# A change to a kernel

A Trainium2 kernel in raw Bass for eight cores. Each change is traced through the code before it is run; then its result is given, and at the end why.

## The inputs

From the reference program:

~~~python
D_MODEL = 1024
BATCH = 1
SEQ = 1024
DEPTH = 1
DEC_BATCH = 8
DEC_SEQ = 1
PAST_LEN = 8192
PAGE_SIZE = 128
MIX_WIDTH = D_MODEL
MLSTM_WIDTH = MIX_WIDTH // 2
N_MLSTM_HEADS = 4
MLSTM_HEAD_DIM = MLSTM_WIDTH // N_MLSTM_HEADS
POOL_WIDTH = MIX_WIDTH - MLSTM_WIDTH
POOL_WINDOWS = (2, 4, 8, 16)
N_POOL_GROUPS = len(POOL_WINDOWS)
POOL_GROUP_DIM = POOL_WIDTH // N_POOL_GROUPS
POOL_BUF = max(POOL_WINDOWS) - 1
D_FF = -(-8 * D_MODEL // (3 * 256)) * 256
CHUNK = 128
IN_COLS = 4 * MLSTM_WIDTH + 2 * N_MLSTM_HEADS + POOL_WIDTH
EPS = 1e-6
kernel_name = "hymba_mlstm_multiscale_pool_decoder_step"
_drawn_inputs = setup_inputs
def setup_inputs(seed: int = 0) -> dict:
    key = jax.random.key(seed)
    ks = jax.random.split(key, 20)
    H, dh = N_MLSTM_HEADS, MLSTM_HEAD_DIM
    nrm = jax.random.normal
    f32 = jnp.float32
    b_i = 0.1 * nrm(ks[6], (DEPTH, H), f32)
    b_f = 3.0 + 0.5 * nrm(ks[7], (DEPTH, H), f32)
    return {
        "x_prompt": nrm(ks[0], (BATCH, SEQ, D_MODEL), f32),
        "x_sample": nrm(ks[1], (DEC_BATCH, DEC_SEQ, D_MODEL), f32),
        "state_mlstm_C": 0.05 * nrm(ks[2], (DEPTH, DEC_BATCH, H, dh, dh), f32),
        "state_mlstm_n": 0.5 * nrm(ks[3], (DEPTH, DEC_BATCH, H, dh), f32),
        "state_mlstm_m": nrm(ks[4], (DEPTH, DEC_BATCH, H), f32),
        "state_pool_buf": nrm(ks[5], (DEPTH, DEC_BATCH, POOL_BUF, POOL_WIDTH), f32),
        "g_mix": 1.0 + 0.05 * nrm(ks[8], (DEPTH, D_MODEL), f32),
        "w_in": nrm(ks[9], (DEPTH, D_MODEL, IN_COLS), f32) * D_MODEL ** -0.5,
        "b_gate": jnp.concatenate([b_i, b_f], axis=-1),
        "g_head": 1.0 + 0.05 * nrm(ks[10], (DEPTH, MLSTM_WIDTH), f32),
        "w_pool": nrm(ks[11], (DEPTH, N_POOL_GROUPS, POOL_GROUP_DIM, POOL_GROUP_DIM), f32) * POOL_GROUP_DIM ** -0.5,
        "pool_scale": 1.0 + 0.1 * nrm(ks[12], (DEPTH, POOL_WIDTH), f32),
        "w_out": nrm(ks[13], (DEPTH, MIX_WIDTH, D_MODEL), f32) * MIX_WIDTH ** -0.5,
        "g_ffn": 1.0 + 0.05 * nrm(ks[14], (DEPTH, D_MODEL), f32),
        "w_gate": nrm(ks[15], (DEPTH, D_MODEL, D_FF), f32) * D_MODEL ** -0.5,
        "w_up": nrm(ks[16], (DEPTH, D_MODEL, D_FF), f32) * D_MODEL ** -0.5,
        "w_down": nrm(ks[17], (DEPTH, D_FF, D_MODEL), f32) * D_FF ** -0.5,
        "g_final": 1.0 + 0.05 * nrm(ks[18], (D_MODEL,), f32),
    }
def setup_inputs(seed=0):
    import zlib
    import numpy as np
    out = dict(_drawn_inputs(seed))
    spreads = {}
    factors = {'g_head': 3.222}
    for name, (base, spread) in spreads.items():
        noise = np.random.default_rng([zlib.crc32(name.encode()), seed]).standard_normal(out[name].shape)
        drawn = base * np.exp(spread * noise) if base else spread * noise
        out[name] = __import__('jax').numpy.asarray(drawn.astype(out[name].dtype))
    for name, factor in factors.items():
        out[name] = (out[name] * factor).astype(out[name].dtype)
    return out
~~~

## The kernel

This version passes the check below. Parts that the changes do not touch are left out, as marked.

~~~python
from contextlib import ExitStack
import numpy as np
import concourse.bass as bass
import concourse.mybir as mybir
F32 = mybir.dt.float32
F32R = mybir.dt.float32r
ACT = mybir.ActivationFunctionType
ALU = mybir.AluOpType
AX = mybir.AxisListType
NCORES = 8
P = 128
T, D = 1024, 1024
KT = D // P
H = G = 4
W = H * P
BUF = 15
WINDOWS = (2, 4, 8, 16)
FT = 2816 // P
# ... lines 19 to 21 left out
E = BUF + P + 1
N = P + 1
C0 = E - N
SAMPLE = N - 1
CHUNK = slice(0, P)
EPS = 1e-6
# ... lines 28 to 33 left out
    out, at = {}, 0
# ... lines 35 to 39 left out
CONST, NCONST = spans(CONST_COLS)
J_KV, J_Q = 0, KT
J_U = J_Q + H
J_O = J_U + G
# ... lines 44 to 56 stand in the diff
UNITS = 4 * H
STEPS = {
    "pool_set": "ones_set*2 half_set rows_zeroed first_lo*4 ubuf_first own_xn_lo",
    "pool_second": "v_tok_one s_decayed win1 win2 win3 win4 h_rstd s_rstd",
# ... lines 61 to 67 stand in the diff
    "dve_decode_gates": "s_f s_m s_args*3 s_diag",
    "dve_chunk": "v_by_tok s_k_out k_by_channel cols_out s_bc state_before exponent gend_out q_scaled weighed wv_out",
# ... lines 70 to 81 stand in the diff
    def inp(name, shape):
        return nc.dram_tensor(name, shape, F32, kind="ExternalInput").ap()
    def outp(name, shape):
        return nc.dram_tensor(name, shape, F32, kind="ExternalOutput").ap()
    x_own_d = inp("x_own", [P, KT, E])
    x_hist_d = inp("x_hist", [HT, P, KT, P])
    x_rows_d = inp("x_rows", [HT, P, D])
    vecs_d = inp("vecs", [P, NVEC])
    consts_d = inp("consts", [P, NCONST])
    w_kv_d = inp("w_kv", [KT, P, KV])
    w_g_d = inp("w_g", [P, KT, 2 * H])
    w_quo_d = inp("w_quo", [3 * H, P, KT, P])
# ... lines 94 to 102 stand in the diff
    C_s_d = outp("C_s", [P, H, P])
    n_s_d = outp("n_s", [P, H])
    m_s_d = outp("m_s", [H, 1])
    buf_s_d = outp("buf_s", [P, G, BUF])
    rows_d = nc.dram_tensor("rows_between", [H, 2, P], F32).ap()
    base = nc.sbuf_base + (-nc.sbuf_base) % 32
    at = [base]
    def place(name, shape, dt=F32):
        size = 4
        for n in shape[1:]:
            size *= n
        t = nc.alloc_sbuf_tensor_at(name, shape, dt, offset=at[0])
        at[0] += size + (-size) % 32
        return t
    vecs = place("vecs_sb", [P, NVEC])
    consts = place("consts_sb", [P, NCONST])
    ones = place("ones", [P, P])
    eps = place("eps", [P, 1])
    warm = place("warm", [P, 1])
    half = place("half", [P, H])
    x_own = place("x_own_sb", [P, KT, E])
# ... lines 124 to 150 left out
    m_row = place("m_row", [H, P])
    ib_row = place("ib_row", [H, P])
    em_row = place("em_row", [H, P])
# ... lines 154 to 159 stand in the diff
    s_bc = place("s_bc", [P, 3, H])
    s_col = place("s_col", [P, 12, H])
    ubuf = place("ubuf", [P, G, BUF + 1])
# ... lines 163 to 170 left out
    k_hist = place("k_hist", [P, HT, W])
    v_hist = place("v_hist", [P, HT, H, P + 1])
    sq = place("sq", [P, KT * E])
    assert at[0] <= nc.sbuf_top, (at[0], nc.sbuf_top)
    at[0] = kv_at
# ... lines 176 to 188 stand in the diff
    C_s = place("C_s_sb", [P, H, P])
    rg_all = nc.alloc_sbuf_tensor_at("rg_all", [P, H, 2, P], F32, offset=at[0])
    sum_a = place("sum_a", [P, G, E])
    sum_b = place("sum_b", [P, G, E])
    means = place("means", [P, G, N])
    mix = place("mix", [P, KT, N])
    xn2 = place("xn2", [P, KT, N])
    gu = place("gu", [P, 2, 2, N])
# ... lines 197 to 215 stand in the diff
    def vec(name, n=None):
        c = vecs[:, VEC[name]]
        return c if n is None else c[:, n:n + 1]
    def rows(name, first, n):
        return vecs[first:first + n, VEC[name]]
    ident = consts[:, CONST["ident"]]
    before = consts[:, CONST["before"]]
# ... lines 223 to 228 left out
    with ExitStack() as ctx:
        def sem(name):
            return ctx.enter_context(nc.semaphore(name))
        ps = ctx.enter_context(nc.psum_tensor("ps", [P, 8, 512], F32))
        ev, step_value = {}, {}
        for stage, names in STEPS.items():
            counter, value = sem(stage), 0
# ... lines 236 to 240 left out
        def at(name, nth=0):
            return ev[name], step_value[name][nth - 1]
        vecs_in, consts_in, x_own_in, wg_in, C_in = (sem(n) for n in ("vecs_in", "consts_in", "x_own_in", "wg_in", "C_in"))
        xh_in = [sem(f"xh_in{i}") for i in range(3)]
        first_in = [[sem(f"first_in{j}_{i}") for i in range(len(FIRST_K))] for j in range(2)]
        ring_in = [sem(f"ring_in{i}") for i in range(NSLOT)]
        half_in = sem("half_in")
        stored = sem("stored")
        rows_out, rows_in = sem("rows_written"), sem("rows_in")
        xh_hi, xh_lo, row_ssq = (sem(n) for n in ("xh_hi", "xh_lo", "row_ssq"))
        rows_at = [sem(f"row_in{i}") for i in range(2)]
        w_hi, w_lo = sem("w_hi"), sem("w_lo")
        kv_done, g_evac, k_evac, v_evac, wv_pool, wv_dve = (sem(n) for n in (
# ... lines 254 to 265 stand in the diff
            if j < J_POOL:
                return unit_done, U_Q + j - J_Q + 1
            if j == J_POOL:
# ... lines 269 to 287 stand in the diff
        def fill(j):
            if j < J_MORE:
                return j // NRING + 1
            rounds, i = divmod(NRING + j - J_MORE, NSLOT)
            return rounds + (J_MORE // NRING if i < NRING else 1)
        def chunk_in(j):
            return ring_in[slot(j)], 16 * fill(j)
        def raw_chunk(j):
            return slots[slot(j)][:, 0:KV if j < J_Q else chunk_dims(j) * P]
        def own_values(t):
            return t.rearrange("p (a c) -> p a c", a=2)[:, :, 0:W // 2]
        def by_tile(t):
            return t.rearrange("p h j -> p j h")
        def hist_bank(j):
            return 3 * (j % 2)
# ... lines 303 to 308 stand in the diff
            return UNIT_BANK[n]
        def unit_cols(n):
            return E if U_U <= n < U_O else N
        def own(n):
            return x_own[:, n, C0:E]
        K_BANK, V_BANK, WORK_BANK = 3, 4, 2
        UNIT_BANK = (5,) + (4, 3) * (U_POOL // 2 - 1) + (4, 7, 2, 3, 4)
        GU_BANK = (0, 2, 4)
        OUT_BANK = (7, 2, 3, 4) * 2
# ... lines 318 to 320 left out
        GATES_AT = 4
        ROWS_IN = (0, 1) * (HT // 2 - 1) + (0, 1, 1)
        OWN_BREAKS = (3, 5, 6)
# ... lines 324 to 330 stand in the diff
            def load_hist(j):
                if j >= 3:
                    sp.wait_ge(xh_lo, j - 2)
                ks = slice(REST_K if j < 2 else 0, KT)
                sp.dma_start(xh_raw[:, j % 3, ks], x_hist_d[j, :, ks]).then_inc(xh_in[j % 3], 16)
            def load_first(j, piece):
                ks = slice(*FIRST_K[piece])
                sp.dma_start(xh_raw[:, j, ks], x_hist_d[j, :, ks]).then_inc(first_in[j][piece], 16)
            def load_rows(j):
                if j == 1:
                    sp.wait_ge(*at("own_ssq"))
                elif j:
                    sp.wait_ge(row_ssq, j if j == HT - 1 else j - 1)
                sp.dma_start(x_rows[ROWS_IN[j]], x_rows_d[j]).then_inc(rows_at[ROWS_IN[j]], 16)
            def source(j):
                if j < J_Q:
                    return w_kv_d[j]
                if j < J_POOL:
                    return w_quo_d[j - J_Q].rearrange("p k n -> p (k n)")
                if j == J_POOL:
# ... lines 351 to 361 stand in the diff
                    for phase_end in FIRST_MORE[j]:
                        sp.wait_ge(*phase_end)
                elif before_ >= 0 and not J_MORE <= j < J_MORE + sum(NMORE):
                    sp.wait_ge(*chunk_used(before_))
                sp.dma_start(raw_chunk(j), source(j)).then_inc(ring_in[slot(j)], 16)
            n_out = [0]
            def store(dst, src):
                sp.dma_start(dst, src).then_inc(stored, 16)
                n_out[0] += 16
            load_first(0, 0)
            sp.dma_start(vecs[:], vecs_d).then_inc(vecs_in, 16)
# ... lines 373 to 383 left out
            sp.dma_start(wg_raw[:], w_g_d).then_inc(wg_in, 16)
            sp.dma_start(x_own[:], x_own_d).then_inc(x_own_in, 16)
            sp.dma_start(consts[:], consts_d).then_inc(consts_in, 16)
# ... lines 387 to 394 left out
            sp.wait_ge(kv_done, HT + 1)
            sp.dma_start(C_s[:], C_d).then_inc(C_in, 16)
            for j in range(J_MORE, J_POOL + NSLOT):
                load_chunk(j)
            sp.wait_ge(*at("state_after"))
            store(C_end_d, C_st[:])
            with nc.allow_non_contiguous_dma(reason="a few words per row"):
                sp.wait_ge(*at("m_scan"))
                store(m_end_d, m_row[:, P - 1:P])
                sp.wait_ge(unit_evac, U_O)
                store(u_end_d, u_fm[:, :, P:P + BUF])
                sp.wait_ge(*at("s_m"))
                store(m_s_d, s_row[:, 1:2])
                sp.wait_ge(*at("ubuf_first"))
                sp.wait_ge(*at("ubuf_last"))
                store(buf_s_d, ubuf[:, :, 1:BUF + 1])
                sp.wait_ge(*at("s_n"))
                store(n_s_d, s_col[:, 2, :])
# ... lines 413 to 423 stand in the diff
            pool.memset(eps[:], EPS).then_inc(ev["ones_set"], 1)
            pool.memset(ones[:], 1.0).then_inc(ev["ones_set"], 1)
            pool.memset(half[:], -0.5).then_inc(ev["half_set"], 1)
            pool.memset(wg_row[:].bitcast(F32), 0.0).then_inc(ev["rows_zeroed"], 1)
            def hist_lo(j):
                pool.wait_ge(xh_hi, j + 1)
                ks = slice(REST_K if j < 2 else 0, KT)
                pool.tensor_tensor(xh_mov[j % 3][:, 1, ks], xh_raw[:, j % 3, ks], xh_mov[j % 3][:, 0, ks].bitcast(F32),
                                   ALU.subtract).then_inc(xh_lo, 1)
# ... lines 433 to 440 left out
            pool.tensor_copy(ubuf[:, :, 0:BUF], vec("buf").rearrange("p (g t) -> p g t", g=G)).then_inc(ev["ubuf_first"], 1)
# ... lines 442 to 475 left out
            def add_squares(made, total, added):
                for n in range(1, KT - 1):
                    pool.wait_ge(made, n + 1)
                    if n > 1:
# ... lines 480 to 486 stand in the diff
                parts = (slice(0, W), slice(W, KV)) if j == 0 else (slice(0, KV),)
                for cols_ in parts:
                    if cols_ == parts[-1]:
                        act.wait_ge(*chunk_in(j))
                    act.activation(kv_hi[:, j, cols_], raw_chunk(j)[:, cols_], ACT.Copy, scale=vec("g_mix", j)).then_inc(w_hi, 1)
            def hist_hi(j):
# ... lines 493 to 495 left out
                ks = slice(REST_K if j < 2 else 0, KT)
                act.activation(xh_mov[j % 3][:, 0, ks], xh_raw[:, j % 3, ks], ACT.Copy).then_inc(xh_hi, 1)
            def first_hi(j, piece):
                act.wait_ge(first_in[j][piece], 16)
                ks = slice(*FIRST_K[piece])
                act.activation(xh_mov[j][:, 0, ks], xh_raw[:, j, ks], ACT.Copy).then_inc(ev["first_hi"], 1)
            def row_squares(j):
                act.wait_ge(rows_at[ROWS_IN[j]], 16 * ROWS_IN[:j + 1].count(ROWS_IN[j]))
                act.activation(x_rows[ROWS_IN[j]], x_rows[ROWS_IN[j]], ACT.Square, accum_out=hist_ssq[:, j:j + 1]).then_inc(row_ssq, 1)
            def hist_keys(j):
                act.wait_ge(kv_done, j + 1)
                act.activation(k_hist[:, j], ps[:, hist_bank(j), :], ACT.Copy).then_inc(k_evac, 1)
            act.dma_start(raw_chunk(0)[:, 0:W], w_kv_d[0, :, 0:W]).then_inc(half_in, 16)
            act.dma_start(raw_chunk(0)[:, W:KV], w_kv_d[0, :, W:KV]).then_inc(ring_in[0], 16)
            act.wait_ge(*at("ones_set"))
            act.activation(warm[:], eps[:], ACT.Sqrt).then_inc(ev["tables"], 1)
# ... lines 512 to 571 left out
            act.activation(gabs[:], gabs[:], ACT.Exp, scale=-1.0).then_inc(ev["f_exp"], 1)
            act.wait_ge(*at("f_exp"))
            act.activation(gabs[:], gabs[:], ACT.Ln, bias=ones[:, 0:1]).then_inc(ev["f_ln"], 1)
# ... lines 575 to 577 left out
            act.activation(rg_row[:, 1, :], rg_row[:, 0, :], ACT.Exp, bias=top[:, 1:2]).then_inc(ev["g_row"], 1)
            act.activation(em_row[:], m_row[:], ACT.Exp, scale=-1.0).then_inc(ev["em_row"], 1)
            act.wait_ge(kv_done, HT + 1)
            act.wait_ge(*at("g_row"))
# ... lines 582 to 592 left out
            act.activation(h_sq[:], h_tok[:], ACT.Square).then_inc(ev["h_squared"], 1)
            for n in range(U_O, U_POOL):
                act.wait_ge(unit_done, n + 1)
                act.activation(o_fm[:, n - U_O, :], ps[:, unit_bank(n), 0:N], ACT.Sigmoid).then_inc(o_evac, 1)
            for n in range(U_POOL, UNITS):
                act.wait_ge(unit_done, n + 1)
                act.activation(mix[:, H + n - U_POOL, :], ps[:, unit_bank(n), 0:N], ACT.Copy, scale=vec("pool_scale", n - U_POOL))\
                   .then_inc(pool_evac, 1)
            for n in range(KT):
# ... lines 602 to 624 stand in the diff
                for i, cols_ in enumerate((slice(0, W), slice(W, KV)) if j == 0 else (slice(0, KV),)):
                    dve.wait_ge(w_hi, i + 1 if j == 0 else j + 2)
                    dve.scalar_tensor_tensor(out=kv_lo[:, j, cols_], in0=raw_chunk(j)[:, cols_], scalar=vec("g_mix", j),
                                             in1=kv_hi[:, j, cols_].bitcast(F32), op0=ALU.mult, op1=ALU.subtract)\
# ... lines 629 to 632 left out
            def across(row, n):
                p, t = row.shape
                return row.rearrange("p (a t) -> p a t", a=1).to_broadcast([p, n, t])
            def unit(n):
                bank = ps[:, unit_bank(n), 0:unit_cols(n)]
                dve.wait_ge(unit_done, n + 1)
                if n < U_U:
                    ins = dve.tensor_copy(q_fm[:, n - U_Q, :], bank)
                else:
                    ins = dve.tensor_copy(u_fm[:, n - U_U, :], bank)
                ins.then_inc(unit_evac, 1)
            def hist_gates(j):
                dve.wait_ge(kv_done, j + 1)
                dve.tensor_copy(ghist[:, j, :].rearrange("p (a h) -> p a h", a=2), hist_vg(j)[:, :, W // 2:VG]).then_inc(g_evac, 1)
            def hist_values(j):
                dve.wait_ge(kv_done, j + 1)
                dve.tensor_copy(v_hist[:, j, :, 0:P].rearrange("p (a h) t -> p a h t", a=2),
                                hist_vg(j)[:, :, 0:W // 2].rearrange("p a (h t) -> p a h t", t=P)).then_inc(v_evac, 1)
            def sample_product(k):
                xs = hn[:, k, E - 1:E]
                if k == 0:
                    dve.wait_ge(*at("own_hn"))
                    dve.wait_ge(*at("own_xn_lo"))
                    ins = dve.tensor_scalar(s_acc[:], raw_chunk(k), xs, None, ALU.mult)
                else:
                    dve.wait_ge(s_added, k)
                    ins = dve.scalar_tensor_tensor(out=s_acc[:], in0=raw_chunk(k), scalar=xs, in1=s_acc[:], op0=ALU.mult,
# ... lines 660 to 800 left out
            for h in range(H):
                ins = dve.scalar_tensor_tensor(out=wt[:, h, :], in0=rg_all[:, h, 0, :], scalar=cols[:, 0, h:h + 1],
# ... lines 803 to 866 left out
            dve.tensor_tensor(C_s[:], C_s[:], s_kv[:], ALU.add).then_inc(ev["s_C"], 1)
# ... lines 868 to 873 left out
            dve.reciprocal(s_col[:, 5, :], s_col[:, 4, :]).then_inc(ev["s_den_inv"], 1)
# ... lines 875 to 882 left out
            dve.tensor_tensor(o_fm[:], o_fm[:], along(vec("g_head"), N), ALU.mult).then_inc(ev["o_gated"], 1)
            dve.wait_ge(*at("outer_own"))
            for h in range(H):
                ins = dve.scalar_tensor_tensor(out=C_st[:, h, :], in0=C_st[:, h, :], scalar=small[:, 5, h:h + 1],
                                               in1=nv[:, h // 2, h % 2, :], op0=ALU.mult, op1=ALU.add)
            ins.then_inc(ev["state_after"], 1)
            dve.wait_ge(*at("s_ssq"))
            dve.tensor_scalar(s_col[:, 8, :], ps[:, 6, 0:H], 1.0 / P, EPS, ALU.mult, ALU.add).then_inc(ev["s_mean"], 1)
            dve.wait_ge(*at("h_turned"))
# ... lines 892 to 895 left out
            dve.tensor_tensor(s_col[:, 10, :], s_col[:, 6, :], s_col[:, 9, :], ALU.mult).then_inc(ev["s_hn"], 1)
            dve.wait_ge(*at("s_hn"))
            dve.tensor_tensor(mix[:, 0:H, SAMPLE], s_col[:, 10, :], o_fm[:, :, SAMPLE], ALU.mult).then_inc(ev["s_mixed"], 1)
# ... lines 899 to 926 stand in the diff
                w = weights(j)
                for i, k in enumerate(ks):
                    ins = pe.matmul(out, w[:, i, :], mov(k), start=begin and i == 0, stop=end and i == len(ks) - 1)
                return ins
            def own_gates():
# ... lines 932 to 934 left out
                for k in range(KT):
                    ins = pe.matmul(out, wg_row[:, k, :], xn_mov[:, k], start=k == 0, stop=k == KT - 1)
                ins.then_inc(ev["gates_done"], 1)
# ... lines 938 to 946 left out
            def own_unit(n):
# ... lines 948 to 952 left out
                pe.wait_ge(*chunk_in(j))
                if n == U_Q:
                    pe.wait_ge(*at("own_hn"))
                plain(ps[:, unit_bank(n), 0:c], j, lambda k: hn[:, k, E - c:E], range(KT)).then_inc(unit_done, 1)
            def tokens(j, x, k):
                return xn_mov[:, k, x, CHUNK] if j == HT else xh_mov[j % 3][:, x, k, :]
# ... lines 959 to 966 left out
            def kv_tokens(tiles, ks, begin=True, end=True):
                terms = ((0, kv_hi), (1, kv_hi), (0, kv_lo))
                for i, k in enumerate(ks):
                    first, last = begin and i == 0, end and i == len(ks) - 1
                    if tiles == (0, 1) and k == 0:
                        order = [(j, x, w) for x, w in terms for j in tiles]
                    else:
                        order = [(j, x, w) for j in tiles for x, w in terms]
                    for j, x, w in order:
# ... lines 976 to 994 left out
                        for part, (out, c) in enumerate(kv_parts(j)):
                            if j == 0 and k == 0 and not x and part < 2:
                                pe.wait_ge(w_lo if w is kv_lo else w_hi, part + 1)
                            ins = pe.matmul(out, tokens(j, x, k), c(w[:, k]), start=first and head, stop=last and w is kv_lo)
# ... lines 999 to 1034 left out
            for h in range(H):
                ins = pe.matmul(ps[:, 6, h:h + 1], s_acc[:, h * P:(h + 1) * P], ones[:, 0:1], start=True, stop=True)
# ... lines 1037 to 1040 left out
            for h in range(H):
                ins = pe.transpose(ps[:, WORK_BANK, h * P:(h + 1) * P], k_tok[:, h, :], ident)
# ... lines 1043 to 1047 left out
            for q, row in enumerate((ib_row, em_row)):
                ins = pe.transpose(ps[:, 6, q * H:(q + 1) * H], row[:], ident[0:H, 0:H])
# ... lines 1050 to 1060 left out
            for h in range(H):
                for j in range(HT):
                    ins = pe.matmul(nv[:, h // 2, h % 2, :], k_hist[:, j, h * P:(h + 1) * P], v_hist[:, j, h, :],
# ... lines 1064 to 1067 left out
            for h in range(H):
                ins = pe.matmul(ps[:, 7, h * P:(h + 1) * P], k_fm[:, h, CHUNK], q_fm[:, h, CHUNK], start=True, stop=True)
# ... lines 1070 to 1077 left out
            for h in range(H):
                pe.matmul(nv[:, h // 2, h % 2, :], pt[:, h, :], v_tok[:, h, :], start=True, stop=False)
                ins = pe.matmul(nv[:, h // 2, h % 2, :], qg[:, h, :], C_st[:, h, :], start=False, stop=True)
# ... lines 1081 to 1085 left out
            for h in range(H):
                ins = pe.matmul(nv[:, h // 2, h % 2, :], k_tok[:, h, :], wv[:, h, :], start=True, stop=True)
# ... lines 1088 to 1097 left out
            for h in range(H):
                ins = pe.matmul(ps[:, 6, h:h + 1], C_s[:, h, :], q_fm[:, h, SAMPLE:SAMPLE + 1], start=True, stop=True)
# ... lines 1100 to 1102 left out
            for h in range(H):
                ins = pe.transpose(ps[:, 5, h * P:(h + 1) * P], h_tok[:, h, :], ident)
# ... lines 1105 to 1117 left out
            pe.matmul(ps[:, 6, 0:H], ones[:], s_col[:, 7, :], start=True, stop=True).then_inc(ev["s_ssq"], 1)
            def out_half(n, ks, begin, end):
                w = weights(J_OUT + n)
                for k in ks:
                    if n == 0 and k >= H:
                        pe.wait_ge(pool_evac, k - H + 1)
                    ins = pe.matmul(ps[:, OUT_BANK[n], 0:N], w[:, k, :], mix[:, k, :], start=begin and k == ks[0],
                                    stop=end and k == ks[-1])
                return ins
            for n in range(4):
                pe.wait_ge(*chunk_in(J_OUT + n))
# ... lines 1129 to 1131 left out
            for n in range(4):
                out_half(n, range(H), False, True).then_inc(out_done, 1)
            for n in range(4, KT):
                pe.wait_ge(*chunk_in(J_OUT + n))
                pe.wait_ge(resid, n - 3)
                out_half(n, range(KT), True, True).then_inc(out_done, 1)
            def sum_of_squares(total, made, added):
                pe.wait_ge(added, KT - 2)
                pe.matmul(ps[:, 6, 0:N], ones[:], total[:], start=True, stop=False)
# ... lines 1141 to 1155 stand in the diff
                        pe.wait_ge(x_gained, KT)
# ... lines 1157 to 1180 stand in the diff
    from concourse.bass_utils import run_bass_kernel_spmd
    def arr(a):
        return np.asarray(a, dtype=np.float32)
    def by_channel(v):
        return arr(v).reshape(-1, P).T
    def tiles(w):
        w = arr(w)
        return np.ascontiguousarray(w.reshape(w.shape[0] // P, P, w.shape[1] // P, P).transpose(2, 1, 0, 3))
# ... lines 1189 to 1191 left out
    shared = {
        "w_kv": np.concatenate([w[:, W:2 * W], w[:, 2 * W:5 * W // 2], w[:, 4 * W:4 * W + H], w[:, 5 * W // 2:3 * W],
                                w[:, 4 * W + H:u_at]], axis=1).reshape(KT, P, KV),
        "w_g": np.ascontiguousarray(w[:, 4 * W:u_at].reshape(KT, P, 2 * H).transpose(1, 0, 2)),
        "w_quo": np.concatenate([tiles(w[:, 0:W]), tiles(w[:, u_at:]), tiles(w[:, 3 * W:4 * W])]),
# ... lines 1197 to 1203 stand in the diff
    b_row[0:H, 0], b_row[32:32 + H, 0] = bias[0:H], bias[H:]
    i = np.arange(P)
    ident = np.eye(P, dtype=np.float32)
    run = np.ones((H, HT), np.float32)
    run[:, 0] = 0.0
    before = (i[:, None] < i[None, :]).astype(np.float32)
    cap = np.where(i[:, None] <= i[None, :], 0.0, NEG).astype(np.float32)
    in_maps = []
    for c in range(NCORES):
        x_own = np.zeros((E, D), np.float32)
# ... lines 1214 to 1238 left out
        in_maps.append(dict(
            shared,
            x_own=np.ascontiguousarray(x_own.reshape(E, KT, P).transpose(2, 1, 0)),
            x_rows=x_hist.reshape(HT, P, D),
            x_hist=np.ascontiguousarray(x_hist.reshape(HT, P, KT, P).transpose(0, 3, 2, 1)),
            vecs=np.ascontiguousarray(np.concatenate([vec_parts[n] for n, _ in VEC_COLS], axis=1)),
            consts=np.ascontiguousarray(np.concatenate([const_parts[n] for n, _ in CONST_COLS], axis=1)),
# ... lines 1246 to 1255 stand in the diff
    n_prompt = C_end[:, :, P].T[None, None]
    m_prompt = last["m_end"].reshape(1, 1, H)
    buf_prompt = last["u_end"].transpose(2, 1, 0).reshape(1, 1, BUF, W)
    C_sample = np.stack([r["C_s"].transpose(1, 2, 0) for r in res])[None]
# ... lines 1260 to 1262 left out
    return tuple(np.ascontiguousarray(a) for a in (
        y_prompt, y_sample, C_prompt, n_prompt, m_prompt, buf_prompt, C_sample, n_sample, m_sample, buf_sample))
~~~

## The check

Each version is built for the chip and then run in the instruction-level simulator with its race detector on. The run must end, and the outputs must be finite and agree with the reference within bounds. A version can fail by a data race, a semaphore race, a deadlock, NaN or inf, wrong values, a read of memory that it has not written, or a refusal by the build. The simulator fills memory that was never written with NaN and refuses most reads of bytes that still belong to an earlier tile. The race detector takes semaphore waits and drains, with what follows from them, as order. Queue order serves between TensorE's matmuls and transposes, except in the row-tile case below; on another engine it does not order a compute instruction's write after an earlier compute instruction's read, whatever the distance. It also counts as data races, when nothing orders them, two engines on one PSUM bank and 32-partition quadrant, reads included; two matmuls from different row tiles of one tiling mode into one bank and quadrant; and two Pool instructions in which different Q7 cores both read or both write the same 16 partitions, the cores being counted from each operand's start partition. A wait on an engine's compute instruction covers its earlier compute instructions. Most reads of SBUF or PSUM bytes last written under another tensor's name are refused, padding included.

## Change 1, to the kernel above

~~~diff
--- before.py
+++ after.py
@@ -44,13 +44,12 @@
 J_POOL = J_O + H
 J_OUT = J_POOL + 1
 J_GU = J_OUT + KT
-J_DOWN = J_GU + 2 * FT
-DOWN_PARTS = ((0, 8), (8, 16), (16, FT))
-NCH = J_DOWN + len(DOWN_PARTS) * KT
+FFN_CHUNKS = 3
+NCH = J_GU + FFN_CHUNKS * FT
 FIRST_K = ((0, 2), (2, 4))
 REST_K = 4
 NRING = 8
-NMORE = (4, 7, 5)
+NMORE = (4, 3, 5)
 NSLOT = NRING + sum(NMORE)
 J_MORE = J_Q + NRING
 U_Q, U_U, U_O, U_POOL = 0, H, 2 * H, 3 * H
@@ -61,7 +60,7 @@
     "act_norm": "tables first_hi*4 own_sq wg_hi*2 own_std own_xn_hi hist_std",
     "act_gates": "gates_rows row_abs row_exp row_ln f_abs f_exp f_ln hist_w g_row em_row s_exp",
     "act_heads": "k_by_tok w_exp h_squared",
-    "act_roots": "ffn_std roots_loaded y_std",
+    "act_roots": "ffn_std roots_loaded y_squared*2 y_std y_first s_y_std",
     "dve_norm": "wg_scaled own_ssq wg_lo*2 own_rstd own_xn own_hn hist_rstd hist_coef std_out",
     "dve_gates": "rows_out row_sum*2 g_scaled g_bias g_all f_min row_min row_lf hist_lf lf_sum b_scan ib_row hist_e "
                  "hist_total e_max e_top m_start m_diag m_scan e_rel r_row hist_wr",
@@ -70,12 +69,12 @@
     "dve_heads": "den_neg den_max den_inv h_out ubuf_last s_ki s_nf s_n s_nq h_ssq h_mean",
     "dve_pool": "pool_mean*4 s_win*4 s_pool_mean pooled s_kv s_C",
     "dve_decode": "s_den_neg s_den_max s_den_inv h_scaled s_h s_sq o_gated state_after s_mean chunk_mixed s_hn s_mixed",
-    "dve_mix": "ffn_rstd y_rstd",
+    "dve_mix": "ffn_rstd x_normed y_gained y_mean y_rstd s_y s_y_sq s_y_sum y_second s_y_rstd s_y_out",
     "pe_gates": "own_ssq_sum gates_done prefix_done e_turned m_spread",
     "pe_chunk": "s_k_sum k_turned cols_turned s_spread outer_done scored num_done outer_own "
                 "v_spread",
     "pe_decode": "s_den s_num h_turned s_ssq",
-    "pe_norms": "ffn_ssq y_ssq",
+    "pe_norms": "ffn_ssq s_reduced s_y_ssq",
 }
 def trunk_program():
     nc = bass.Bass("TRN2", target_bir_lowering=False)
@@ -94,9 +93,11 @@
     w_pool_d = inp("w_pool", [P, G, P])
     w_out_d = inp("w_out", [KT, P, KT, P])
     w_gu_d = inp("w_gu", [2 * FT, P, KT, P])
-    w_down_d = inp("w_down", [KT, P, FT, P])
+    w_down_d = inp("w_down", [FT, P, D])
+    g_row_d = inp("g_row", [P, D])
     C_d = inp("state_C", [P, H, P])
-    y_d = outp("y", [P, KT, N])
+    y_d = outp("y", [P, D])
+    y_s_d = outp("y_s", [P, KT])
     C_end_d = outp("C_end", [P, H, P + 1])
     m_end_d = outp("m_end", [H, 1])
     u_end_d = outp("u_end", [P, G, BUF])
@@ -154,6 +155,9 @@
     rg_row = place("rg_row", [H, 2, P])
     cols = place("cols", [P, 2, H])
     small = place("small", [P, 8, H])
+    y_part = place("y_part", [P, 5])
+    s_part = place("s_part", [P, 3])
+    s_out = place("s_out", [P, 3, KT])
     hist_ssq = place("hist_ssq", [P, HT])
     s_row = place("s_row", [H, 8])
     s_diag = place("s_diag", [H, 3, H])
@@ -176,13 +180,16 @@
     q_fm = place("q_fm", [P, H, N])
     o_fm = place("o_fm", [P, H, N])
     u_fm = place("u_fm", [P, G, E])
+    acc_s = nc.alloc_sbuf_tensor_at("acc_s", [P, D], F32, offset=at[0])
     wt = place("wt", [P, H, P])
     pt = place("pt", [P, H, P])
     qg = place("qg", [P, H, P])
     k_tok = place("k_tok", [P, H, P])
+    y_tok = nc.alloc_sbuf_tensor_at("y_tok", [P, D], F32, offset=at[0])
     v_tok = place("v_tok", [P, H, P + 1])
     wv = place("wv", [P, H, P + 1])
     C_st = place("C_st", [P, H, P + 1])
+    g_tok = nc.alloc_sbuf_tensor_at("g_tok", [P, D], F32, offset=at[0])
     h_tok = place("h_tok", [P, H, P])
     h_sq = place("h_sq", [P, H, P])
     s_kv = place("s_kv", [P, H, P])
@@ -197,19 +204,21 @@
     more = [place("more_0", [P, NMORE[0], KT * P])]
     assert at[0] <= own_at, (at[0], own_at)
     at[0] = own_at
-    hid_f = place("hid_f", [P, 2, N])
+    wd_hi = place("wd_hi", [P, 3, D], F32R)
+    wd_lo = place("wd_lo", [P, 3, D], F32R)
+    hid_hi = place("hid_hi", [P, 3, P], F32R)
+    hid_lo = place("hid_lo", [P, 3, P], F32R)
+    hid = place("hid", [P, 3, N])
+    prod = place("prod", [P, 2, N])
     sig = place("sig", [P, 2, N])
-    hid = place("hid", [P, FT, N])
     more.append(place("more_1", [P, NMORE[1], KT * P]))
     assert at[0] <= hist_end
     at[0] = hist_end
     sq2 = place("sq2", [P, KT, N])
     rstd2 = place("rstd2", [P, N])
     x_total = place("x_total", [P, N])
-    y_total = place("y_total", [P, N])
     root = place("root", [P, 1])
-    y_g = place("y_g", [P, KT, N])
-    y_out = place("y_out", [P, KT, N])
+    xn2n = place("xn2n", [P, KT, N])
     more.append(place("more_2", [P, NMORE[2], KT * P]))
     assert at[0] <= nc.sbuf_top
     slots = [ring[:, i] for i in range(NRING)] + [m[:, i] for m, n in zip(more, NMORE) for i in range(n)]
@@ -254,12 +263,13 @@
             "kv_done", "g_evac", "k_evac", "v_evac", "wv_pool", "wv_dve"))
         unit_done, s_added, unit_evac, o_evac, pool_evac = (sem(n) for n in (
             "unit_done", "s_added", "unit_evac", "o_evac", "pool_evac"))
-        out_done, resid, x_gained, x_sq, x_added, y_added = (sem(n) for n in (
-            "out_done", "resid", "x_gained", "x_sq", "x_added", "y_added"))
+        out_done, resid, x_gained, x_sq, x_added = (sem(n) for n in (
+            "out_done", "resid", "x_gained", "x_sq", "x_added"))
         gate_done, gu_done, gu_norm, sig_done, gu_prod, hid_done = (sem(n) for n in (
             "gate_done", "gu_done", "gu_norm", "sig_done", "gu_prod", "hid_done"))
-        down_part, down_done, x_final, y_sq, y_gained, y_ready = (sem(n) for n in (
-            "down_part", "down_done", "x_final", "y_sq", "y_gained", "y_ready"))
+        hid_high, hid_split, wd_high, wd_split, s_prod, down_done, half_done = (sem(n) for n in (
+            "hid_high", "hid_split", "wd_high", "wd_split", "s_prod", "down_done", "half_done"))
+        g_tok_in = sem("g_tok_in")
         def chunk_used(j):
             if j < J_Q:
                 return s_added, j + 1
@@ -269,19 +279,11 @@
                 return unit_done, UNITS
             if j < J_GU:
                 return out_done, j - J_OUT + 1
-            if j < J_DOWN:
-                f, up = divmod(j - J_GU, 2)
-                return (gu_done if up else gate_done), f + 1
-            n, part = divmod(j - J_DOWN, len(DOWN_PARTS))
-            if part == len(DOWN_PARTS) - 1:
-                return down_done, n + 1
-            return down_part, (len(DOWN_PARTS) - 1) * n + part + 1
+            f, part = divmod(j - J_GU, FFN_CHUNKS)
+            return (gate_done, gu_done, s_prod)[part], f + 1
         def chunk_dims(j):
             if j == J_POOL:
                 return G
-            if j >= J_DOWN:
-                a, b = DOWN_PARTS[(j - J_DOWN) % len(DOWN_PARTS)]
-                return b - a
             return KT
         def slot(j):
             return j % NRING if j < J_MORE else (NRING + j - J_MORE) % NSLOT
@@ -303,6 +305,8 @@
         def hist_vg(j):
             b = hist_bank(j)
             return ps[:, b + 1:b + 3, 0:VG]
+        def j_down(f):
+            return J_GU + FFN_CHUNKS * f + 2
         def weights(j):
             return raw_chunk(j).rearrange("p (k n) -> p k n", n=P)
         def unit_bank(n):
@@ -324,7 +328,11 @@
         WV_POOL = (0, 1, 2)
         WV_BREAK = 4
         TOTAL_COL = 64
-        DOWN_BANK = (7, 0, 2, 3, 4, 5, 1, 7)
+        Y_BANK = 6
+        S_BANK, S_SSQ_BANK = 2, 3
+        RAW_FROM = 3
+        DOWN_FIRST = 2
+        S_BEFORE = 4
         block = ctx.enter_context(nc.Block())
         @block.sync
         def _(sp):
@@ -351,11 +359,10 @@
                     return w_pool_d.rearrange("p g n -> p (g n)")
                 if j < J_GU:
                     return w_out_d[j - J_OUT].rearrange("p k n -> p (k n)")
-                if j < J_DOWN:
-                    return w_gu_d[j - J_GU].rearrange("p k n -> p (k n)")
-                n, part = divmod(j - J_DOWN, len(DOWN_PARTS))
-                a, b = DOWN_PARTS[part]
-                return w_down_d[n, :, a:b, :].rearrange("p k n -> p (k n)")
+                f, part = divmod(j - J_GU, FFN_CHUNKS)
+                if part == 2:
+                    return w_down_d[f]
+                return w_gu_d[2 * f + part].rearrange("p k n -> p (k n)")
             def load_chunk(j):
                 before_ = j - (NRING if j < J_MORE else NSLOT)
                 if j in FIRST_MORE:
@@ -413,11 +420,16 @@
             sp.wait_ge(*at("s_C"))
             store(C_s_d, C_s[:])
             for j in range(J_POOL + NSLOT, NCH):
+                if j == NCH - FFN_CHUNKS:
+                    sp.wait_ge(*at("h_turned"))
+                    sp.dma_start(g_tok[:], g_row_d).then_inc(g_tok_in, 16)
                 load_chunk(j)
-            for part in range(2):
-                sp.wait_ge(y_ready, part + 1)
-                ks = slice(part * KT // 2, (part + 1) * KT // 2)
-                store(y_d[:, ks], y_out[:, ks])
+            sp.wait_ge(*at("y_first"))
+            store(y_d[:, 0:W], y_tok[:, 0:W])
+            sp.wait_ge(*at("y_second"))
+            store(y_d[:, W:], y_tok[:, W:])
+            sp.wait_ge(*at("s_y_out"))
+            store(y_s_d, s_out[:, 2, :])
             sp.wait_ge(stored, n_out[0])
         @block.gpsimd
         def _(pool):
@@ -480,7 +492,6 @@
                         pool.wait_ge(added, n - 1)
                     pool.tensor_tensor(total[:], sq2[:, 0, :] if n == 1 else total[:], sq2[:, n, :], ALU.add).then_inc(added, 1)
             add_squares(x_sq, x_total, x_added)
-            add_squares(y_sq, y_total, y_added)
         @block.scalar
         def _(act):
             def hi(j):
@@ -602,23 +613,43 @@
                 act.wait_ge(resid, n + 1)
                 act.activation(xn2[:, n, :], own(n), ACT.Copy, scale=vec("g_ffn", n)).then_inc(x_gained, 1)
                 act.activation(sq2[:, n, :], own(n), ACT.Square).then_inc(x_sq, 1)
+            def wd_high_part(f):
+                act.wait_ge(*chunk_in(j_down(f)))
+                if f >= 3:
+                    act.wait_ge(down_done, f - 2)
+                act.activation(wd_hi[:, f % 3, :], raw_chunk(j_down(f)), ACT.Copy).then_inc(wd_high, 1)
+            wd_high_part(0)
+            wd_high_part(1)
             act.wait_ge(*at("ffn_ssq"))
             act.activation(rstd2[:], ps[:, 6, 0:N], ACT.Sqrt, bias=eps[:], scale=1.0 / D).then_inc(ev["ffn_std"], 1)
             for f in range(FT):
-                act.wait_ge(gu_norm, f + 1)
                 if f >= 2:
                     act.wait_ge(hid_done, f - 1)
-                act.activation(sig[:, f % 2, :], gu[:, f % 2, 0, :], ACT.Sigmoid).then_inc(sig_done, 1)
-            for n in range(KT):
-                if n == 0:
-                    act.activation(root[:], eps[:], ACT.Sqrt).then_inc(ev["roots_loaded"], 1)
-                    act.wait_ge(x_added, KT - 2)
-                    act.wait_ge(*at("ffn_ssq"))
-                act.wait_ge(x_final, n + 1)
-                act.activation(sq2[:, n, :], own(n), ACT.Square).then_inc(y_sq, 1)
-                act.activation(y_g[:, n, :], own(n), ACT.Copy, scale=vec("g_final", n)).then_inc(y_gained, 1)
-            act.wait_ge(*at("y_ssq"))
-            act.activation(rstd2[:], ps[:, 6, 0:N], ACT.Sqrt, bias=eps[:], scale=1.0 / D).then_inc(ev["y_std"], 1)
+                if f < RAW_FROM:
+                    act.wait_ge(gu_norm, f + 1)
+                    act.activation(sig[:, f % 2, :], gu[:, f % 2, 0, :], ACT.Sigmoid).then_inc(sig_done, 1)
+                else:
+                    act.wait_ge(gate_done, f + 1)
+                    act.activation(sig[:, f % 2, :], ps[:, GU_BANK[f % 3], 0:N], ACT.Sigmoid).then_inc(sig_done, 1)
+                act.wait_ge(hid_done, f + 1)
+                if f >= 3:
+                    act.wait_ge(down_done, f - 2)
+                act.activation(hid_hi[:, f % 3, :], hid[:, f % 3, CHUNK], ACT.Copy).then_inc(hid_high, 1)
+                if f + 2 < FT:
+                    wd_high_part(f + 2)
+            act.activation(root[:], eps[:], ACT.Sqrt).then_inc(ev["roots_loaded"], 1)
+            for i in range(2):
+                act.wait_ge(half_done, i + 1)
+                act.activation(xn2n[:].rearrange("p k t -> p (k t)")[:, i * W:(i + 1) * W], ps[:, Y_BANK + i, :], ACT.Square,
+                               accum_out=y_part[:, i:i + 1]).then_inc(ev["y_squared"], 1)
+            act.wait_ge(*at("y_mean"))
+            act.wait_ge(*at("y_squared", 2))
+            act.activation(y_part[:, 3:4], y_part[:, 1:2], ACT.Sqrt, bias=y_part[:, 2:3], scale=1.0 / D).then_inc(ev["y_std"], 1)
+            act.wait_ge(*at("y_gained"))
+            act.wait_ge(*at("y_rstd"))
+            act.activation(y_tok[:, 0:W], y_tok[:, 0:W], ACT.Copy, scale=y_part[:, 4:5]).then_inc(ev["y_first"], 1)
+            act.wait_ge(*at("s_y_ssq"))
+            act.activation(s_part[:, 1:2], ps[:, S_SSQ_BANK, 0:1], ACT.Sqrt, bias=eps[:], scale=1.0 / D).then_inc(ev["s_y_std"], 1)
         @block.vector
         def _(dve):
             def lo(j):
@@ -899,28 +930,77 @@
             for n in range(KT):
                 dve.wait_ge(out_done, n + 1)
                 dve.tensor_tensor(own(n), ps[:, OUT_BANK[n], 0:N], own(n), ALU.add).then_inc(resid, 1)
+            def wd_low_part(f):
+                dve.wait_ge(wd_high, f + 1)
+                if f >= 3:
+                    dve.wait_ge(down_done, f - 2)
+                dve.tensor_tensor(wd_lo[:, f % 3, :], raw_chunk(j_down(f)), wd_hi[:, f % 3, :].bitcast(F32), ALU.subtract)\
+                   .then_inc(wd_split, 1)
+            def sample_part(f):
+                dve.wait_ge(hid_done, f + 1)
+                h_s = hid[:, f % 3, SAMPLE:SAMPLE + 1]
+                if f == 0:
+                    ins = dve.tensor_scalar(acc_s[:], raw_chunk(j_down(f)), h_s, None, ALU.mult)
+                else:
+                    dve.wait_ge(s_prod, f)
+                    ins = dve.scalar_tensor_tensor(out=acc_s[:], in0=raw_chunk(j_down(f)), scalar=h_s, in1=acc_s[:],
+                                                   op0=ALU.mult, op1=ALU.add)
+                ins.then_inc(s_prod, 1)
+            wd_low_part(0)
+            wd_low_part(1)
             dve.wait_ge(*at("ffn_std"))
             dve.reciprocal(rstd2[:], rstd2[:]).then_inc(ev["ffn_rstd"], 1)
             dve.wait_ge(*at("ffn_rstd"))
             for f in range(FT):
                 b, s = GU_BANK[f % 3], f % 2
-                dve.wait_ge(gu_done, f + 1)
-                dve.tensor_tensor(gu[:, s], ps[:, b:b + 2, 0:N], across(rstd2[:], 2), ALU.mult).then_inc(gu_norm, 1)
-                dve.wait_ge(gu_norm, f + 1)
-                dve.tensor_tensor(hid_f[:, s, :], gu[:, s, 0, :], gu[:, s, 1, :], ALU.mult).then_inc(gu_prod, 1)
+                if f < RAW_FROM:
+                    dve.wait_ge(gu_done, f + 1)
+                    dve.tensor_tensor(gu[:, s], ps[:, b:b + 2, 0:N], across(rstd2[:], 2), ALU.mult).then_inc(gu_norm, 1)
+                    dve.wait_ge(gu_norm, f + 1)
+                    dve.tensor_tensor(prod[:, s, :], gu[:, s, 0, :], gu[:, s, 1, :], ALU.mult).then_inc(gu_prod, 1)
+                else:
+                    dve.wait_ge(sig_done, f + 1)
+                    dve.tensor_tensor(prod[:, s, :], ps[:, b, 0:N], sig[:, s, :], ALU.mult).then_inc(gu_prod, 1)
                 dve.wait_ge(gu_prod, f + 1)
-                dve.wait_ge(sig_done, f + 1)
-                dve.tensor_tensor(hid[:, f, :], hid_f[:, s, :], sig[:, s, :], ALU.mult).then_inc(hid_done, 1)
-            for n in range(KT):
-                dve.wait_ge(down_done, n + 1)
-                dve.tensor_tensor(own(n), ps[:, DOWN_BANK[n], 0:N], own(n), ALU.add).then_inc(x_final, 1)
+                if f < RAW_FROM:
+                    dve.wait_ge(sig_done, f + 1)
+                    dve.tensor_tensor(hid[:, f % 3, :], prod[:, s, :], sig[:, s, :], ALU.mult).then_inc(hid_done, 1)
+                else:
+                    dve.wait_ge(gu_done, f + 1)
+                    dve.tensor_tensor(hid[:, f % 3, :], ps[:, b + 1, 0:N], prod[:, s, :], ALU.mult).then_inc(hid_done, 1)
+                if f == 0:
+                    dve.tensor_tensor(xn2n[:], xn2[:], across(rstd2[:], KT), ALU.mult).then_inc(ev["x_normed"], 1)
+                dve.wait_ge(hid_high, f + 1)
+                if f >= 3:
+                    dve.wait_ge(down_done, f - 2)
+                dve.tensor_tensor(hid_lo[:, f % 3, :], hid[:, f % 3, CHUNK], hid_hi[:, f % 3, :].bitcast(F32), ALU.subtract)\
+                   .then_inc(hid_split, 1)
+                sample_part(f)
+                if f + 2 < FT:
+                    wd_low_part(f + 2)
+            dve.wait_ge(g_tok_in, 16)
+            dve.wait_ge(half_done, 1)
+            dve.wait_ge(*at("y_squared", 1))
+            dve.tensor_tensor(y_tok[:, 0:W], ps[:, Y_BANK, :], g_tok[:, 0:W], ALU.mult).then_inc(ev["y_gained"], 1)
+            dve.tensor_scalar(y_part[:, 2:3], y_part[:, 0:1], 1.0 / D, EPS, ALU.mult, ALU.add).then_inc(ev["y_mean"], 1)
             dve.wait_ge(*at("y_std"))
-            dve.reciprocal(rstd2[:], rstd2[:]).then_inc(ev["y_rstd"], 1)
+            dve.reciprocal(y_part[:, 4:5], y_part[:, 3:4]).then_inc(ev["y_rstd"], 1)
+            dve.wait_ge(*at("s_reduced"))
+            dve.tensor_tensor(s_out[:, 0, :], ps[:, S_BANK, 0:KT], x_own[:, :, E - 1], ALU.add).then_inc(ev["s_y"], 1)
+            dve.wait_ge(*at("s_y"))
+            dve.tensor_tensor(s_out[:, 1, :], s_out[:, 0, :], s_out[:, 0, :], ALU.mult).then_inc(ev["s_y_sq"], 1)
+            dve.wait_ge(*at("s_y_sq"))
+            dve.tensor_reduce(s_part[:, 0:1], s_out[:, 1, :], AX.X, ALU.add).then_inc(ev["s_y_sum"], 1)
             dve.wait_ge(*at("y_rstd"))
-            dve.wait_ge(y_gained, KT)
-            for part in range(2):
-                ks = slice(part * KT // 2, (part + 1) * KT // 2)
-                dve.tensor_tensor(y_out[:, ks], y_g[:, ks], across(rstd2[:], KT // 2), ALU.mult).then_inc(y_ready, 1)
+            dve.wait_ge(half_done, 2)
+            dve.wait_ge(*at("y_squared", 2))
+            dve.scalar_tensor_tensor(out=y_tok[:, W:], in0=ps[:, Y_BANK + 1, :], scalar=y_part[:, 4:5], in1=g_tok[:, W:],
+                                     op0=ALU.mult, op1=ALU.mult).then_inc(ev["y_second"], 1)
+            dve.wait_ge(*at("s_y_std"))
+            dve.reciprocal(s_part[:, 2:3], s_part[:, 1:2]).then_inc(ev["s_y_rstd"], 1)
+            dve.wait_ge(*at("s_y_rstd"))
+            dve.scalar_tensor_tensor(out=s_out[:, 2, :], in0=s_out[:, 0, :], scalar=s_part[:, 2:3], in1=vec("g_final"),
+                                     op0=ALU.mult, op1=ALU.mult).then_inc(ev["s_y_out"], 1)
         @block.tensor
         def _(pe):
             def plain(out, j, mov, ks, begin=True, end=True):
@@ -1141,15 +1221,42 @@
                 pe.wait_ge(made, KT)
                 return pe.matmul(ps[:, 6, 0:N], ones[:], sq2[:, KT - 1, :], start=False, stop=True)
             pe.wait_ge(*at("s_mean"))
+            def down(f):
+                pe.wait_ge(hid_split, f + 1)
+                pe.wait_ge(wd_split, f + 1)
+                if f == 0:
+                    pe.wait_ge(*at("ffn_std"))
+                terms = ((hid_hi, wd_hi), (hid_hi, wd_lo), (hid_lo, wd_hi))
+                if f == FT - 1:
+                    order = [(t, i) for i in range(2) for t in terms]
+                else:
+                    order = [(t, i) for t in terms for i in range(2)]
+                for (h, w), i in order:
+                    first, last = f == 0 and (h, w) == terms[0], f == FT - 1 and (h, w) == terms[-1]
+                    ins = pe.matmul(ps[:, Y_BANK + i, :], h[:, f % 3, :], w[:, f % 3, i * W:(i + 1) * W], start=first, stop=last)
+                    if last:
+                        ins.then_inc(half_done, 1)
+                if f < FT - 1:
+                    ins.then_inc(down_done, 1)
+            def residual():
+                for n in range(KT):
+                    pe.matmul(ps[:, Y_BANK + n // H, n % H * P:(n % H + 1) * P], own(n)[:, CHUNK], ident, start=False, stop=False)
+            def sample_sums(ns):
+                for n in ns:
+                    ins = pe.matmul(ps[:, S_BANK, n:n + 1], acc_s[:, n * P:(n + 1) * P], ones[:, 0:1], start=True, stop=True)
+                return ins
             for f in range(FT):
+                x_in = xn2n if f >= RAW_FROM else xn2
                 for up in range(2):
-                    j = J_GU + 2 * f + up
+                    j = J_GU + FFN_CHUNKS * f + up
                     pe.wait_ge(*chunk_in(j))
                     if up == 0:
                         if f >= 3:
-                            pe.wait_ge(gu_norm, f - 2)
+                            pe.wait_ge(hid_done, f - 2)
                         elif f:
                             pe.wait_ge(resid, KT)
+                        if f == RAW_FROM:
+                            pe.wait_ge(*at("x_normed"))
                     if f == 0 and up == 0:
                         pe.wait_ge(x_gained, KT - 1)
                         plain(ps[:, GU_BANK[0], 0:N], j, lambda k: xn2[:, k, :], range(KT - 1), end=False)
@@ -1157,24 +1264,23 @@
                         pe.matmul(ps[:, GU_BANK[0], 0:N], weights(j)[:, KT - 1, :], xn2[:, KT - 1, :], start=False, stop=True)\
                           .then_inc(gate_done, 1)
                         continue
-                    plain(ps[:, GU_BANK[f % 3] + up, 0:N], j, lambda k: xn2[:, k, :], range(KT))\
+                    plain(ps[:, GU_BANK[f % 3] + up, 0:N], j, lambda k: x_in[:, k, :], range(KT))\
                         .then_inc(gu_done if up else gate_done, 1)
                     if f == 0:
                         sum_of_squares(x_total, x_sq, x_added).then_inc(ev["ffn_ssq"], 1)
-            for n in range(KT):
-                for part, (a, b) in enumerate(DOWN_PARTS):
-                    j = J_DOWN + len(DOWN_PARTS) * n + part
-                    pe.wait_ge(*chunk_in(j))
-                    if part == 0 and DOWN_BANK[n] in DOWN_BANK[:n]:
-                        pe.wait_ge(x_final, DOWN_BANK.index(DOWN_BANK[n]) + 1)
-                    out, w = ps[:, DOWN_BANK[n], 0:N], weights(j)
-                    for f in range(a, b):
-                        if n == 0:
-                            pe.wait_ge(hid_done, f + 1)
-                        ins = pe.matmul(out, w[:, f - a, :], hid[:, f, :], start=f == 0, stop=f == FT - 1)
-                    ins.then_inc(down_done if b == FT else down_part, 1)
-            pe.wait_ge(*at("ffn_std"))
-            sum_of_squares(y_total, y_sq, y_added).then_inc(ev["y_ssq"], 1)
+                if f == DOWN_FIRST:
+                    down(0)
+                if f >= DOWN_FIRST and f < FT - 1:
+                    down(f - 1)
+            residual()
+            down(FT - 2)
+            pe.wait_ge(s_prod, FT)
+            pe.wait_ge(hid_done, FT)
+            sample_sums(range(0, S_BEFORE))
+            down(FT - 1)
+            sample_sums(range(S_BEFORE, KT)).then_inc(ev["s_reduced"], 1)
+            pe.wait_ge(*at("s_y_sum"))
+            pe.matmul(ps[:, S_SSQ_BANK, 0:1], ones[:], s_part[:, 0:1], start=True, stop=True).then_inc(ev["s_y_ssq"], 1)
     return nc
 def kernel(x_prompt, x_sample, state_mlstm_C, state_mlstm_n, state_mlstm_m, state_pool_buf, g_mix, w_in, b_gate, g_head,
            w_pool, pool_scale, w_out, g_ffn, w_gate, w_up, w_down, g_final):
@@ -1197,7 +1303,8 @@
         "w_pool": np.ascontiguousarray(arr(w_pool)[0].transpose(1, 0, 2)),
         "w_out": tiles(w_out[0]),
         "w_gu": np.ascontiguousarray(np.stack([tiles(w_gate[0]), tiles(w_up[0])], axis=1).reshape(2 * FT, P, KT, P)),
-        "w_down": tiles(w_down[0]),
+        "w_down": np.ascontiguousarray(arr(w_down)[0].reshape(FT, P, D)),
+        "g_row": np.ascontiguousarray(np.broadcast_to(arr(g_final).reshape(1, D), (P, D))),
     }
     bias = arr(b_gate)[0]
     b_row = np.zeros((P, 1), np.float32)
@@ -1246,10 +1353,8 @@
             state_C=np.ascontiguousarray(arr(state_mlstm_C)[0, c].transpose(2, 0, 1)),
         ))
     res = run_bass_kernel_spmd(trunk_program(), in_maps, core_ids=list(range(NCORES))).results
-    def tokens(c):
-        return res[c]["y"].transpose(2, 1, 0).reshape(N, D)
-    y_prompt = np.concatenate([tokens(c)[CHUNK] for c in range(NCORES)])[None]
-    y_sample = np.stack([tokens(c)[SAMPLE] for c in range(NCORES)])[:, None]
+    y_prompt = np.concatenate([res[c]["y"] for c in range(NCORES)])[None]
+    y_sample = np.stack([res[c]["y_s"].T.reshape(D) for c in range(NCORES)])[:, None]
     last = res[NCORES - 1]
     C_end = last["C_end"]
     C_prompt = C_end[:, :, 0:P].transpose(1, 2, 0)[None, None]
~~~

### Trace

**Step 1. The diff in order.**
- Constants: each f now has three chunks (gate, up, down). NCH = 29 + 66 = 95 and NMORE = (4, 3, 5), so NSLOT = 20.
- STEPS: act_roots, dve_mix and pe_norms get new names.
- DRAM: w_down becomes [22, 128, 1024], y becomes [128, 1024]; g_row and y_s are new.
- SBUF: y_part, s_part and s_out are added. acc_s lies over wt and pt, y_tok over v_tok and wv, g_tok over h_tok and h_sq. wd_hi/lo, hid_hi/lo, hid (3 slots), prod and xn2n are new.
- Semaphores, `chunk_used`, `source` and `j_down` follow the new chunk order.
- SP: loads g_tok at j == 92 and has new stores. Pool: the y squares are gone.
- ACT, DVE, PE: split down projection into banks 6 and 7, sample column via acc_s, new final norm.
- Host: layouts of w_down, g_row, y, y_s.

**Step 2. Slots and fills.** With NSLOT = 20, chunks 16..27 take slots 8..19. Chunk 28 has slot (8 + 12) % 20 = 0 and before_ = 8, whose slot is 8 % 8 = 0. Its fill is 1 + 2 = 3, after chunks 0 and 8. Chunk 36 has slot 8, before_ = 16, fill 2. Chunk 94 waits for chunk 74, index 45: f = 15, part 0, gate_done 16. Slots and counts agree.

Does `s_prod` cover every reader of a down chunk? ACT reads it for wd_hi, DVE waits `wd_high` before wd_lo, and `sample_part(f)` comes after `wd_low_part(f)` on DVE. The s_prod increment therefore covers all three.

**Step 3. Space.** Between own_at and hist_end the old total is 1056 + 1056 + 11360 + 7·4096 = 42144. The new one is 24576 + 3072 + 1568 + 2112 + 3·4096 = 43616, which is 1472 more. The persistent tiles add 160. After hist_end the total falls by 4672. The limits, and the FIRST_MORE table, stand in left-out lines, so the margin cannot be formed and remains a small doubt.

**Step 4. Aliases.** acc_s needs 4096 bytes = wt 2048 + pt 2048. y_tok needs 4096 of v_tok and wv (2080 each with padding). g_tok needs 4096 = h_tok + h_sq. Is anything read under a new name before being written under it? acc_s is fully written at f = 0 by `dve.tensor_scalar(acc_s[:], ...)`; y_tok by y_gained and y_second; g_tok by its DMA.

Old readers: DVE waited `outer_own` before state_after, which covers PE's reads of pt, v_tok and wv. For g_tok, SP waits `h_turned`, the transposes of h_tok. The waits from h_sq's reduction to those transposes stand in left-out lines, though the listed steps h_ssq, h_mean, h_rstd, h_scaled form that chain. No overlap found open.

**Step 5. PE order and deadlock.** f = 2 runs down(0) and down(1), f = 3 runs down(2), f = 20 runs down(19), f = 21 none; then residual, down(20), down(21). All 22 are issued once, and down_done reaches 21.

Can the rings lock? In loop f, ACT's `wd_high_part(f + 2)` waits `down_done` f, which is down(f-1), issued by PE after gate/up f. That needs hid_split f and wd_split f, both from DVE's earlier trips. At f = 1 it needs down(0), issued after PE's f = 2, whose gate/up wait for resid and their chunks. At f = 19 it needs down(18), issued at PE's f = 19. PE's gate f waits `hid_done` f-2, two trips back. SP loads ahead: the chunk for wd f+2 is 37 + 3f, whose predecessor belongs to f-4. No cycle appears.

**Step 6. Buffer reuse.** hid_hi, hid_lo, wd_hi and wd_lo have three slots; each write for f >= 3 waits `down_done` f-2, down(f-3). For hid's slot, ACT's read is covered by DVE's wait on `hid_high`, and DVE's own sample read by `s_prod`, waited in the next sample_part. prod is covered by the wait on hid_done. sig is rewritten after hid_done f-1. All these have a wait.

**Step 7. PSUM.** Gate/up use pairs 0/1, 2/3, 4/5. In the raw path ACT reads bank b, DVE reads b after `sig_done`, then b+1 after `gu_done`; PE returns to the pair after hid_done. Bank 6 held the ffn sum, and down(0) waits `ffn_std`, ACT's read. Bank 7 was last read by resid, and PE waits resid KT at f = 1.

At the end, down(21) finishes bank 6 first and increments half_done, then works in bank 7. ACT squares bank 6, DVE waits `y_squared` 1 before reading it; bank 7 goes the same way with `y_squared` 2. Bank 2 was last used by f = 19, and `pe.wait_ge(hid_done, FT)` precedes the sample sums. Bank 3 is written after s_y_sum. No pair of engines meets.

**Step 8. Accumulation.** start is set for f = 0, first term, in both banks; each covers all 512 columns. The Trainium skill's PSUM page says that a matmul without `first_mm` adds where the bit is set, so the residual transposes add to the partial sums. `own(n)[:, CHUNK].T @ ident` lands at bank 6 + n // 4, columns (n % 4)·128, which is channel 128n. The sample sums' starts in bank 2 clear only bits, and their columns differ, so earlier sums stay.

**Step 9. Arithmetic.** xn2n = xn2·rstd2 from f = 3, with PE waiting `x_normed`; f < 3 normalises after the product. Both give silu(gate)·up. The three split terms omit only lo·lo. y_mean gives ssq0/D + EPS, used as bias for sqrt(ssq1/D + ...). The first half is y·g·rstd through ACT, the second through DVE. The sample is acc_s reduced over partitions, plus x_own[:, :, E-1], times g_final by channel; `y_s.T.reshape(D)` matches it.

ACT's squares overwrite xn2n only after half_done, past PE's last read of it.

**Step 10. Event order and operands.** ACT emits ffn_std, roots_loaded, y_squared twice, y_std, y_first, s_y_std as listed. DVE emits ffn_rstd, x_normed, y_gained, y_mean, y_rstd, s_y, s_y_sq, s_y_sum, y_second, s_y_rstd, s_y_out as listed. Each new DVE instruction has at most one PSUM tensor input, and its SBUF inputs start at partition 0. ACT at the tail waits y_mean and y_rstd, both ahead of DVE's wait on s_y_std.

**Step 11. Weighing.** No fault follows from the printed lines. The riskiest new access is down(0)'s write to bank 6 after the ffn sum, closed by `pe.wait_ge(*at("ffn_std"))`. What remains is the unseen space margin and FIRST_MORE. The forecast is that the version should pass.

Verdict before the run: it passes the check (chance of passing: 84 in 100).

### Result

The version passed the check. It also gave the right result on a Trainium2 chip.

## Why change 1 passed

A near version failed with a data race:

~~~text
PsumBankConflict: PSUM bank conflict (core 0): DVE READ(ps) and the earlier Activation READ(ps) both use PSUM bank 6, partitions 0-31, and nothing orders them: the earlier instruction is Activation instruction #155 and engine DVE is only synchronized with Activation instructions through #153.
Prior Instruction I-807 : ACT Activation out=[dt.float32@xn2n_137_set:[[1032, 128], [1, 512]], dt.float32@y_part_81_set:[[5, 128], [1, 1]]] in=[dt.float32@ps_set+3072:[[4096, 128], [1, 512]], 0, 1, 0] func=ActivationFunctionType.Square  update:S[act_roots]++1
[cut]
~~~

From that version to this one (the hunks that bear on the fault; 3 others are left out):

~~~diff
--- before.py
+++ after.py
@@ -979,11 +980,8 @@
                     wd_low_part(f + 2)
             dve.wait_ge(g_tok_in, 16)
-            for i in range(2):
-                dve.wait_ge(half_done, i + 1)
-                dve.tensor_tensor(y_tok[:, i * W:(i + 1) * W], ps[:, Y_BANK + i, :], g_tok[:, i * W:(i + 1) * W], ALU.mult)\
-                   .then_inc(ev["y_gained"], 1)
-                if i == 0:
-                    dve.wait_ge(*at("y_squared", 1))
-                    dve.tensor_scalar(y_part[:, 2:3], y_part[:, 0:1], 1.0 / D, EPS, ALU.mult, ALU.add).then_inc(ev["y_mean"], 1)
+            dve.wait_ge(half_done, 1)
+            dve.wait_ge(*at("y_squared", 1))
+            dve.tensor_tensor(y_tok[:, 0:W], ps[:, Y_BANK, :], g_tok[:, 0:W], ALU.mult).then_inc(ev["y_gained"], 1)
+            dve.tensor_scalar(y_part[:, 2:3], y_part[:, 0:1], 1.0 / D, EPS, ALU.mult, ALU.add).then_inc(ev["y_mean"], 1)
             dve.wait_ge(*at("y_std"))
             dve.reciprocal(y_part[:, 4:5], y_part[:, 3:4]).then_inc(ev["y_rstd"], 1)
@@ -995,5 +993,8 @@
             dve.tensor_reduce(s_part[:, 0:1], s_out[:, 1, :], AX.X, ALU.add).then_inc(ev["s_y_sum"], 1)
             dve.wait_ge(*at("y_rstd"))
-            dve.tensor_scalar(y_tok[:, W:], y_tok[:, W:], y_part[:, 4:5], None, ALU.mult).then_inc(ev["y_second"], 1)
+            dve.wait_ge(half_done, 2)
+            dve.wait_ge(*at("y_squared", 2))
+            dve.scalar_tensor_tensor(out=y_tok[:, W:], in0=ps[:, Y_BANK + 1, :], scalar=y_part[:, 4:5], in1=g_tok[:, W:],
+                                     op0=ALU.mult, op1=ALU.mult).then_inc(ev["y_second"], 1)
             dve.wait_ge(*at("s_y_std"))
             dve.reciprocal(s_part[:, 2:3], s_part[:, 1:2]).then_inc(ev["s_y_rstd"], 1)
~~~

The likeliest break is at the tail, in banks 6 and 7, which both ACT and DVE must read. After `half_done` ACT squares each bank. DVE needs the same sums for `y_tok`, and `half_done` alone would release both engines onto one bank.

This version makes DVE follow ACT. `dve.wait_ge(*at("y_squared", 1))` stands before the read of `ps[:, Y_BANK, :]`, and `dve.wait_ge(*at("y_squared", 2))` before the read of `ps[:, Y_BANK + 1, :]`. ACT is then finished with each bank.

The near version's loop had only `dve.wait_ge(half_done, i + 1)` before its `tensor_tensor`; its `y_squared` wait came after the bank 6 read. The message names ACT #155, a Square reading `ps_set+3072`, which is bank 6 (6 × 512), and says DVE was synchronized only through #153. The DVE instruction is not printed, but the printed lines hold only one DVE read of bank 6 that can follow that Square: the `y_gained` product of trip i = 0. Bank 7 had the same gap at i = 1, and no printed message shows it.

The deciding rule is that two engines may not touch one bank and quadrant unordered, reads included. The check and the message state it, and the PSUM page of the Trainium skill measures ScalarE-read against VectorE-read as a collision on trn2.

The trace in hindsight. Step 7 decided it: it found "DVE waits `y_squared` 1 before reading it" and the same for bank 7, which is exactly where the near version failed. Step 11 ranked another place, `down(0)` after `ffn_std`, as riskiest.

Step 5 has a false count: "PE's gate f waits `hid_done` f-2, two trips back". Value f-2 is reached by DVE's trip f-3, three trips back; the absence of a cycle stands.

Step 3 left the space margin and `FIRST_MORE` to left-out lines, and step 4 inferred the chain from `h_sq` to `h_turned` from step names. The pass settles that the build accepted the space, and that the check found no race or deadlock there.

To carry over. When a change makes ScalarE and VectorE both consume one matmul result in PSUM, check that one engine waits on the other's read of each bank; a shared wait on the matmul's semaphore orders neither reader against the other.
